# A change to a kernel

A Trainium2 kernel in Tile. Each change is traced through the code before it is run; then its result is given, and at the end why.

## The inputs

From the reference program:

~~~python
D_MODEL = 2048
BATCH = 1
SEQ = 128
DEPTH = 1
DEC_BATCH = 1
DEC_SEQ = 256
PAST_LEN = 128
GRID_W = 64
GLA_HEADS = 4
GLA_DK = 128
GLA_DV = 256
GLA_KEY_WIDTH = GLA_HEADS * GLA_DK
GLA_VAL_WIDTH = GLA_HEADS * GLA_DV
GLA_RANK = 16
GLA_TAU = 16.0
FOURIER_GROUPS = 4
FOURIER_GROUP_DIM = 256
FOURIER_WIDTH = FOURIER_GROUPS * FOURIER_GROUP_DIM
IN_COLS = 2 * GLA_KEY_WIDTH + 2 * GLA_VAL_WIDTH + 2 * GLA_RANK + FOURIER_WIDTH
FFN_HIDDEN = ((8 * D_MODEL + 3 * 256 - 1) // (3 * 256)) * 256
N_MOD = 6
EPS = 1e-6
kernel_name = "hybrid_gla_fnet_diffusion_step"
_drawn_inputs = setup_inputs
def setup_inputs(seed: int = 0) -> dict:
    key = jax.random.key(seed)
    ks = jax.random.split(key, 32)
    f32 = jnp.float32
    nrm = lambda i, shape, s: (jax.random.normal(ks[i], shape, f32) * s)
    gain = lambda i, shape: 1.0 + 0.05 * jax.random.normal(ks[i], shape, f32)
    st_shape = (DEC_BATCH, DEPTH, GLA_HEADS, GLA_DK, GLA_DV)
    return {
        'x_prompt': nrm(0, (BATCH, SEQ, D_MODEL), 1.0),
        'x_sample': nrm(1, (DEC_BATCH, DEC_SEQ, D_MODEL), 1.0),
        'state_gla_fwd': nrm(2, st_shape, 1.0),
        'state_gla_bwd': nrm(3, st_shape, 1.0),
        'c': nrm(4, (DEC_BATCH, D_MODEL), 1.0),
        'c_ctx': nrm(5, (D_MODEL,), 1.0),
        'w_ada': nrm(6, (DEPTH, D_MODEL, N_MOD * D_MODEL), D_MODEL ** -0.5),
        'b_ada': nrm(7, (DEPTH, N_MOD * D_MODEL), 0.02),
        'norm_pre_mix': gain(8, (DEPTH, D_MODEL)),
        'norm_post_mix': gain(9, (DEPTH, D_MODEL)),
        'norm_pre_ffn': gain(10, (DEPTH, D_MODEL)),
        'norm_post_ffn': gain(11, (DEPTH, D_MODEL)),
        'w_in': nrm(12, (DEPTH, D_MODEL, IN_COLS), D_MODEL ** -0.5),
        'w_a2_fwd': nrm(13, (DEPTH, GLA_RANK, GLA_KEY_WIDTH), GLA_RANK ** -0.5),
        'b_a_fwd': nrm(14, (DEPTH, GLA_KEY_WIDTH), 0.1),
        'w_a2_bwd': nrm(15, (DEPTH, GLA_RANK, GLA_KEY_WIDTH), GLA_RANK ** -0.5),
        'b_a_bwd': nrm(16, (DEPTH, GLA_KEY_WIDTH), 0.1),
        'gla_out_norm': gain(17, (DEPTH, GLA_HEADS, GLA_DV)),
        'w_br_gla': nrm(18, (DEPTH, GLA_VAL_WIDTH, D_MODEL), GLA_VAL_WIDTH ** -0.5),
        'w_br_four': nrm(19, (DEPTH, FOURIER_WIDTH, D_MODEL), FOURIER_WIDTH ** -0.5),
        'w_gate': nrm(20, (DEPTH, D_MODEL, 2 * D_MODEL), D_MODEL ** -0.5),
        'b_gate': nrm(21, (DEPTH, 2 * D_MODEL), 0.02),
        'w_out': nrm(22, (DEPTH, D_MODEL, D_MODEL), D_MODEL ** -0.5),
        'w_ffn_gate': nrm(23, (DEPTH, D_MODEL, FFN_HIDDEN), D_MODEL ** -0.5),
        'w_ffn_up': nrm(24, (DEPTH, D_MODEL, FFN_HIDDEN), D_MODEL ** -0.5),
        'w_ffn_down': nrm(25, (DEPTH, FFN_HIDDEN, D_MODEL), FFN_HIDDEN ** -0.5),
    }
def setup_inputs(seed=0):
    import zlib
    import numpy as np
    out = dict(_drawn_inputs(seed))
    spreads = {}
    factors = {'state_gla_fwd': 6.813, 'state_gla_bwd': 6.951, 'gla_out_norm': 3.031, 'b_gate': 8.0}
    for name, (base, spread) in spreads.items():
        noise = np.random.default_rng([zlib.crc32(name.encode()), seed]).standard_normal(out[name].shape)
        drawn = base * np.exp(spread * noise) if base else spread * noise
        out[name] = __import__('jax').numpy.asarray(drawn.astype(out[name].dtype))
    for name, factor in factors.items():
        out[name] = (out[name] * factor).astype(out[name].dtype)
    return out
~~~

## The kernel

This version passes the check below. Parts that the changes do not touch are left out, as marked.

~~~python
import math
from contextlib import ExitStack
import numpy as np
import concourse.bass as bass
import concourse.tile as tile
from concourse import mybir
from concourse._compat import with_exitstack
from concourse.masks import make_identity
F32 = mybir.dt.float32
F32R = mybir.dt.float32r
U32 = mybir.dt.uint32
AF = mybir.ActivationFunctionType
ALU = mybir.AluOpType
PSUM = bass.MemoryType.PSUM
DRAM = bass.MemoryType.DRAM
P = 128
D = 2048
KT = D // P
TC = 128
TL = 256
T = TC + TL
CH = 64
NH = 4
DK = 128
DV = 256
TAU = 16.0
EPS = 1e-6
FF = 5632
FT = FF // P
FC = 4
NFC = FT // FC
# ... lines 32 to 40 stand in the diff
def _constants():
    c = np.zeros((P, NC), np.float32)
    j = np.arange(P)[:, None]
    i = np.arange(P)[None, :]
    same = (j // CH) == (i // CH)
    c[:, 0:128] = (same & (j <= i)) / TAU
# ... lines 47 to 54 stand in the diff
        c[:, C_SELR + 32 * k + k] = 1.0
    ch = np.arange(256)[:, None]
    jj = np.arange(128)[None, :]
    cos = np.cos(2 * np.pi * ((ch * jj) % 256) / 256.0)
    sin = np.sin(2 * np.pi * ((ch * jj) % 256) / 256.0)
    cos2 = cos.copy()
    cos2[:, 0:1] = np.cos(np.pi * ch)
# ... lines 62 to 70 left out
            c[:, base + k * w : base + (k + 1) * w] = m.reshape(kk, P, n).transpose(1, 0, 2).reshape(P, w)
    return c
@with_exitstack
def tile_step(ctx: ExitStack, tc: tile.TileContext, a, o):
    nc = tc.nc
    PE, ACT, DVE, POOL, SP = nc.tensor, nc.scalar, nc.vector, nc.gpsimd, nc.sync
# ... lines 77 to 83 stand in the diff
    spad = const.tile([P, KT, 32], F32, name="spad")
    POOL.memset(spad, 0.0)
    cols = const.tile([P, 6, KT], F32, name="cols_b")
    norms = const.tile([P, 4, KT], F32, name="norms")
    bgate = const.tile([P, 32], F32, name="bgate")
    gnorm = const.tile([P, 8], F32, name="gnorm")
    eps_t = const.tile([P, 1], F32, name="eps_t")
    ones = const.tile([P, P], F32, name="ones")
    POOL.memset(eps_t, EPS)
    POOL.memset(ones, 1.0)
    ident = const.tile([P, P], F32, name="ident")
    make_identity(nc, ident)
    A = {}
    def alloc_A():
        return (
            actp.tile([P, KT, T], F32R, tag="A_hi", name="A_hi"),
            actp.tile([P, KT, T], F32R, tag="A_lo", name="A_lo"),
# ... lines 101 to 107 stand in the diff
        ACT.copy(hi, raw)
        DVE.tensor_sub(lo, raw, hi.bitcast(F32))
        return hi, lo
    def gemm(dst, w, x, kts, n=P, n0=0, k0=0, first=True, last=True):
        for k in range(kts):
            for j, (wi, xi) in enumerate(((0, 0), (0, 1), (1, 0))):
                PE.matmul(
# ... lines 115 to 127 stand in the diff
                nxt[0] += 1
        for gs, body in units:
            body(lambda: ready.pop(0), feed)
    def proj(pool, x, dst):
        def body(take, feed):
            p = pool.tile([P, T], F32, tag="mm", name="pmm")
            for g in range(2):
# ... lines 135 to 149 stand in the diff
        xn = lambda k: xn2[k // 8][:, k % 8, :]
        for q in range(4):
# ... lines 152 to 160 stand in the diff
        ACT.activation(spad[:, :, 0:2], cond, AF.Silu)
# ... lines 162 to 200 stand in the diff
                    op0=ALU.mult, op1=ALU.add,
# ... lines 202 to 229 stand in the diff
        lr = pg.tile([33, T], F32, name="lr")
# ... lines 231 to 236 stand in the diff
                for t in range(3):
                    PE.transpose(kr[:, t, :], kT[:, h, t * P : (t + 1) * P], ident)
                krs = pg.tile([P, 3, P], F32, tag="krs", name="krs")
                ACT.copy(krs, kr)
                yield
                qin, kout, atts, dec, ebs = [], [], [], [], []
                for d in range(2):
                    z = pss.tile([P, 3, P], F32, tag="side", name="z")
                    for t in range(3):
                        c0 = d * 512 + h * P
# ... lines 247 to 258 stand in the diff
                    DVE.tensor_sub(lal, la, lah.bitcast(F32))
                    yield
                    bT = pss.tile([P, T], F32, tag="side", name="bT")
                    for t in range(3):
                        for j, l in enumerate((lah, lal)):
                            PE.matmul(
                                bT[:, t * P : (t + 1) * P], l[:, t, :], tri[:, d * P : (d + 1) * P],
                                start=j == 0, stop=j == 1,
                            )
                    sx = pss.tile([P, 3, P], F32, tag="side", name="sx")
                    for j, l in enumerate((lah, lal)):
# ... lines 270 to 349 stand in the diff
                    yield
            rs = pg.tile([P, 3, 4], F32, name="rs")
            ACT.activation(rs, ss, AF.Sqrt, bias=eps_t[:, 0:1], scale=1.0 / DV)
            DVE.reciprocal(rs, rs)
            for t in range(3):
                for h in range(NH):
                    z = on[:, t, h * DV : (h + 1) * DV]
                    DVE.tensor_scalar_mul(z, z, rs[:, t, h : h + 1])
                yield
        to = lambda dst: proj(psm, hT, dst)
# ... lines 360 to 363 left out
        def gate(i):
            def f(p):
                g = pg.tile([P, T], F32, tag="gz", name="gz", bufs=2)
                ACT.activation(g, p, AF.Identity, bias=bgate[:, i : i + 1])
                SP.dma_start(gates_d[i], g)
            return f
        def gcol(i):
            def f(p):
                g = pg.tile([P, T], F32, tag="gs", name="gs", bufs=2)
                ACT.activation(g, p, AF.Silu)
                g2 = pg.tile([P, T], F32, tag="gs2", name="gs2", bufs=2)
                DVE.tensor_scalar_mul(g2, g, gnorm[:, i : i + 1])
                pt = pss.tile([P, T], F32, tag="side", name="pt")
                for t in range(3):
                    PE.transpose(pt[:, t * P : (t + 1) * P], on[:, t, i * P : (i + 1) * P], ident)
                og = pg.tile([P, T], F32, tag="og", name="og", bufs=2)
                DVE.tensor_mul(og, g2, pt)
                ACT.copy(oT[0][:, i, :], og)
                DVE.tensor_sub(oT[1][:, i, :], og, oT[0][:, i, :].bitcast(F32))
            return f
        win = lambda i: two(a["w_in"], i)
# ... lines 385 to 439 stand in the diff
    )
    with ExitStack() as s:
        pc = s.enter_context(tc.tile_pool(name="pc", bufs=1))
        psm = s.enter_context(tc.tile_pool(name="psmC", bufs=3, space=PSUM))
        pss = s.enter_context(tc.tile_pool(name="pssC", bufs=4, space=PSUM))
        cd = pc.tile([P, NC - C_CSR], F32, name="cd")
        SP.dma_start(cd, a["consts"][:, C_CSR:NC])
# ... lines 447 to 452 left out
                    px = pss.tile([P, 384], F32, tag="side", name="px")
# ... lines 454 to 461 left out
                    pf = pss.tile([P, T], F32, tag="side", name="pf")
# ... lines 463 to 478 left out
            g = pc.tile([P, T], F32, tag="gate", name="gate", bufs=2)
# ... lines 480 to 486 left out
                p = psm.tile([P, T], F32, tag="mm", name="pmm")
# ... lines 488 to 493 left out
        def branch_b(i):
            def body(take, feed):
# ... lines 496 to 499 left out
                p = psm.tile([P, T], F32, tag="mm", name="pmm")
                gemm(p, take(), fT, 8)
                feed()
                y = pc.tile([P, T], F32, tag="yb", name="yb", bufs=2)
                DVE.tensor_mul(y, g, p)
                DVE.tensor_add(y, y, mA[i])
# ... lines 506 to 512 stand in the diff
        ga = lambda i: ([a["w_br_gla"][i]], branch_a(i))
        gb = lambda i: ([a["w_br_four"][i]], branch_b(i))
        df = dft()
        def side():
            while next(df, 1) is None:
                for _ in range(2):
# ... lines 519 to 526 stand in the diff
        rest = []
        for i in range(KT):
            rest.append(gb(i))
            if i + LEAD < KT:
                rest.append(ga(i + LEAD))
        run(rest, ada)
    mT = mg["T"]
    segs = ((0, TC, 0), (TC, T, 1))
# ... lines 535 to 597 stand in the diff
                ACT.activation(sg, p, AF.Silu)
                st["sg"] = sg
            def up_dst(j):
                def dst(p):
                    if "h" not in st:
                        st["h"] = (
# ... lines 604 to 610 stand in the diff
                    DVE.tensor_sub(hl[:, j, :], hf, hh[:, j, :].bitcast(F32))
                return dst
# ... lines 613 to 637 stand in the diff
        sts = [{} for _ in range(NFC)]
        for c in range(NFC + 1):
            if c < NFC:
# ... lines 641 to 661 stand in the diff
    return w.reshape(k // (P * kg), kg, P, m // n, n).transpose(3, 0, 2, 1, 4).reshape(m // n, -1, P, G)
def kernel(**inputs):
    import concourse.bacc as _bacc
    import concourse.tile as _tile
    from concourse import mybir as _mybir
    from concourse.bass_utils import run_bass_kernel_spmd as _run
    x = {k: np.asarray(v) for k, v in inputs.items()}
# ... lines 669 to 686 left out
    a2 = np.zeros((33, 1024), np.float32)
# ... lines 688 to 692 left out
    d["w_gate"] = _tiles(x["w_gate"][0])
    d["w_br_gla"] = _tiles(x["w_br_gla"][0])[:, 0]
    order = np.concatenate([np.arange(128), [128], np.arange(255, 128, -1)])
    order = (np.arange(4)[:, None] * 256 + order[None]).ravel()
    d["w_br_four"] = _tiles(x["w_br_four"][0][order])[:, 0]
    d["w_out"] = _tiles(x["w_out"][0])
    d["w_g"] = _tiles(x["w_ffn_gate"][0])
    d["w_u"] = _tiles(x["w_ffn_up"][0])
# ... lines 701 to 721 left out
~~~

## The check

Each version is built for the chip and then run in the instruction-level simulator with its race detector on. The run must end, and the outputs must be finite and agree with the reference within bounds. A version can fail by a data race, a semaphore race, a deadlock, NaN or inf, wrong values, a read of memory that it has not written, or a refusal by the build. The simulator fills memory that was never written with NaN and refuses most reads of bytes that still belong to an earlier tile. Tile gives a tile its slot at its first write; tiles of one tag take their slots in the order in which the code first writes them, while other ready work may be reordered; a deadlock over slots is found when the kernel is built.

## Change 1, to the kernel above

~~~diff
--- before.py
+++ after.py
@@ -32,9 +32,9 @@
 G = 1024
 C_TRI = 0
 C_MASK = 512
-C_SELS = 768
-C_SELR = 770
-C_CSR = 834
+C_SELS = 640
+C_SELR = C_SELS + 2
+C_CSR = C_SELR + 64
 C_CT = C_CSR + 768
 C_LT = C_CT + 384
 NC = C_LT + 3 * 512
@@ -47,8 +47,9 @@
     c[:, 128:256] = (same & (j >= i)) / TAU
     c[:, 256:384] = (same & (j > i)) / TAU
     c[:, 384:512] = (same & (j < i)) / TAU
-    c[:, C_MASK : C_MASK + 128] = same & (j <= i)
-    c[:, C_MASK + 128 : C_MASK + 256] = same & (j >= i)
+    jc, ic = j % CH, np.arange(CH)[None, :]
+    c[:, C_MASK : C_MASK + CH] = jc <= ic
+    c[:, C_MASK + CH : C_MASK + 2 * CH] = jc >= ic
     r = np.arange(P)
     for k in range(2):
         c[:, C_SELS + k] = (r % 32) == k
@@ -77,7 +78,7 @@
     ctx.enter_context(nc.allow_non_contiguous_dma(reason="small column loads"))
     const = ctx.enter_context(tc.tile_pool(name="const", bufs=1))
     actp = ctx.enter_context(tc.tile_pool(name="actp", bufs=1))
-    wp = ctx.enter_context(tc.tile_pool(name="wp", bufs=3))
+    wp = ctx.enter_context(tc.tile_pool(name="wp", bufs=4))
     dram = ctx.enter_context(tc.tile_pool(name="dram", bufs=1, space=DRAM))
     cond = const.tile([P, KT, 2], F32, name="cond")
     SP.dma_start(cond, a["cond"])
@@ -101,7 +102,7 @@
         )
     hT = alloc_A()
     def prep(src):
-        raw = wp.tile([P, G], F32, tag="raw", name="raw")
+        raw = wp.tile([P, G], F32, tag="raw", name="raw", bufs=2)
         hi = wp.tile([P, G], F32R, tag="whi", name="whi")
         lo = wp.tile([P, G], F32R, tag="wlo", name="wlo")
         SP.dma_start(raw, src)
@@ -115,13 +116,22 @@
                     dst, w[wi][:, k * n + n0 : k * n + n0 + P], x[xi][:, k0 + k, :],
                     start=first and k == 0 and j == 0, stop=last and k == kts - 1 and j == 2,
                 )
-    AHEAD = 2
-    def run(units, side=None, steps=1):
+    AHEAD = 3
+    def paced(gen, rate):
+        due = 0.0
+        while True:
+            due += rate
+            while due >= 1.0:
+                due -= 1.0
+                if next(gen, 1) is not None:
+                    return
+            yield
+    def run(units, side=None):
         srcs = [g for u in units for g in u[0]]
         ready = [prep(g) for g in srcs[:AHEAD]]
         nxt = [len(ready)]
         def feed():
-            for _ in range(steps if side is not None else 0):
+            if side is not None:
                 next(side, None)
             if nxt[0] < len(srcs):
                 ready.append(prep(srcs[nxt[0]]))
@@ -135,15 +145,43 @@
                 gemm(p, take(), x, 8, k0=8 * g, first=g == 0, last=g == 1)
                 feed()
             dst(p)
+        body.dst = dst
         return body
     def two(w, i):
         return [w[i, 0], w[i, 1]]
+    def add_sq(pool, total, src, first):
+        if first:
+            ACT.activation(total, src, AF.Square)
+            return
+        sq = pool.tile([P, T], F32, tag="sq", name="sq")
+        ACT.activation(sq, src, AF.Square)
+        DVE.tensor_add(total, total, sq)
+    def tok_sum(dst, src):
+        for t in range(3):
+            PE.matmul(dst[:, t : t + 1], src[:, t * P : (t + 1) * P], ones[:, 0:1], start=True, stop=True)
+    def rsqrt(dst, src, scale):
+        ACT.activation(dst, src, AF.Sqrt, bias=eps_t[:, 0:1], scale=scale)
+        DVE.reciprocal(dst, dst)
+    def rows(pool, dst, r):
+        dg = pool.tile([P, T], F32, tag="diag", name="diag", bufs=1)
+        for t in range(3):
+            DVE.tensor_scalar_mul(dg[:, t * P : (t + 1) * P], ident, r[:, t : t + 1])
+        PE.matmul(dst, ones, dg, start=True, stop=True)
+    msx = const.tile([P, 3], F32, name="msx")
     vrow = actp.tile([P, 3, 1024], F32, tag="B_hi", name="vrow")
     mods = const.tile([P, 6, KT, 2], F32, name="mods")
     with ExitStack() as s:
         pa = s.enter_context(tc.tile_pool(name="pa", bufs=1))
         pb = s.enter_context(tc.tile_pool(name="pb", bufs=2))
         ps = s.enter_context(tc.tile_pool(name="psA", bufs=1, space=PSUM))
+        cst = pa.tile([P, 66], F32, name="cstA")
+        SP.dma_start(cst, a["consts"][:, C_SELS : C_SELS + 66])
+        SP.dma_start(cols, a["b_ada"])
+        slabs = {}
+        def load_slab(kb):
+            slabs[kb] = pb.tile([P, KT, 256], F32, tag="slab", name="slab", bufs=3)
+            SP.dma_start(slabs[kb], a["w_ada1"][kb])
+        load_slab(0)
         xn2 = (
             actp.tile([P, 8, T], F32, tag="C_hi", name="xn0"), actp.tile([P, 8, T], F32, tag="C_lo", name="xn1"),
         )
@@ -152,9 +190,6 @@
             SP.dma_start(
                 xn2[q // 2][:, 4 * (q % 2) : 4 * (q % 2) + 4, :], a["xT"][:, 4 * q : 4 * q + 4, :],
             )
-        cst = pa.tile([P, 66], F32, name="cstA")
-        SP.dma_start(cst, a["consts"][:, C_SELS : C_SELS + 66])
-        SP.dma_start(cols, a["b_ada"])
         SP.dma_start(norms, a["norms"])
         SP.dma_start(bgate, a["b_gate"])
         SP.dma_start(gnorm, a["gnorm"])
@@ -162,39 +197,58 @@
         bsc1 = const.tile([P, 2, KT], F32, name="bsc1")
         DVE.tensor_scalar_add(bsc1[:, 0, :], cols[:, 1, :], 1.0)
         DVE.tensor_scalar_add(bsc1[:, 1, :], cols[:, 4, :], 1.0)
-        pada = ps.tile([P, 512], F32, name="pada")
+        pv = [ps.tile([P, 512], F32, name=f"pv{i}") for i in range(6)]
+        pgv = ps.tile([P, 2, 256], F32, name="pgv")
+        pmod = ps.tile([P, 2, 4], F32, name="pmod")
+        qs = pa.tile([P, T], F32, name="qsA")
         for k in range(KT):
-            sq = pb.tile([P, T], F32, tag="sq", name="sq", bufs=2)
-            ACT.activation(sq, xn(k), AF.Square)
-            PE.matmul(pada[:, 0:T], ones, sq, start=k == 0, stop=k == KT - 1)
+            add_sq(pb, qs, xn(k), k == 0)
+        tok_sum(pmod[:, 0, 0:3], qs)
+        DVE.tensor_scalar_mul(msx, pmod[:, 0, 0:3], 1.0 / D)
+        r0 = pa.tile([P, 3], F32, name="r0")
+        rsqrt(r0, msx, 1.0)
+        rows(pb, pv[5][:, 0:T], r0)
         rstd = pa.tile([P, T], F32, name="rstdA")
-        ACT.activation(rstd, pada[:, 0:T], AF.Sqrt, bias=eps_t[:, 0:1], scale=1.0 / D)
-        DVE.reciprocal(rstd, rstd)
-        pv = [ps.tile([P, 512], F32, name=f"pv{i}") for i in range(6)]
-        pmod = ps.tile([P, 512], F32, name="pmod")
+        ACT.copy(rstd, pv[5][:, 0:T])
+        def vprod(kb, w):
+            js = ((0, w[0]), (0, w[1]), (1, w[0]))
+            tg = [(t, g) for t in range(3) for g in range(2)]
+            if kb < KT - 1:
+                order = [(j, t, g) for j in range(3) for t, g in tg]
+            else:
+                order = [(j, t, g) for t, g in tg for j in range(3)]
+            for j, t, g in order:
+                x_, w_ = js[j]
+                PE.matmul(
+                    pv[2 * t + g], hT[x_][:, kb, t * P : (t + 1) * P], w_[:, g * 512 : (g + 1) * 512],
+                    start=kb == 0 and j == 0, stop=kb == KT - 1 and j == 2,
+                )
+        prev = None
         for kb in range(KT):
-            slab = pb.tile([P, KT, 256], F32, tag="slab", name="slab", bufs=3)
-            SP.dma_start(slab, a["w_ada1"][kb])
-            wvh, wvl = prep(a["w_v"][kb])
+            if kb:
+                load_slab(kb)
+            slab = slabs.pop(kb)
+            wv = prep(a["w_v"][kb])
             for k in range(KT):
                 q = 32 * (k % 4)
                 PE.matmul(
-                    pada[q : q + 32, 0:256], spad[:, k, :], slab[:, k, :], start=k < 4, stop=k >= KT - 4,
+                    pgv[q : q + 32, kb % 2, :], spad[:, k, :], slab[:, k, :], start=k < 4, stop=k >= KT - 4,
                 )
             ev = pb.tile([P, 256], F32, tag="ev", name="ev")
-            ACT.copy(ev, pada[:, 0:256])
+            ACT.copy(ev, pgv[:, kb % 2, :])
+            pm = pmod[:, kb % 2, :]
             for m in range(2):
                 PE.matmul(
-                    pmod[:, 2 * m : 2 * m + 2], ev[:, m * P : (m + 1) * P], cst[:, 0:2], start=True, stop=True,
+                    pm[:, 2 * m : 2 * m + 2], ev[:, m * P : (m + 1) * P], cst[:, 0:2], start=True, stop=True,
                 )
-            DVE.tensor_scalar_add(mods[:, 0, kb, :], pmod[:, 0:2], cols[:, 0, kb : kb + 1])
+            DVE.tensor_scalar_add(mods[:, 0, kb, :], pm[:, 0:2], cols[:, 0, kb : kb + 1])
             DVE.tensor_scalar(
-                mods[:, 1, kb, :], pmod[:, 2:4], bsc1[:, 0, kb : kb + 1], norms[:, 0, kb : kb + 1],
+                mods[:, 1, kb, :], pm[:, 2:4], bsc1[:, 0, kb : kb + 1], norms[:, 0, kb : kb + 1],
                 op0=ALU.add, op1=ALU.mult,
             )
-            hx = pb.tile([P, T], F32, tag="hx", name="hx", bufs=2)
+            hx = pb.tile([P, T], F32, tag="hx", name="hx")
             DVE.tensor_mul(hx, xn(kb), rstd)
-            hf = pb.tile([P, T], F32, tag="hf", name="hf", bufs=2)
+            hf = pb.tile([P, T], F32, tag="hf", name="hf")
             for lo, hi, c in ((0, TC, 0), (TC, T, 1)):
                 DVE.tensor_scalar(
                     hf[:, lo:hi], hx[:, lo:hi], mods[:, 1, kb, c : c + 1], mods[:, 0, kb, c : c + 1],
@@ -202,28 +256,66 @@
                 )
             ACT.copy(hT[0][:, kb, :], hf)
             DVE.tensor_sub(hT[1][:, kb, :], hf, hT[0][:, kb, :].bitcast(F32))
-            for j, (x_, w_) in enumerate(((0, wvh), (0, wvl), (1, wvh))):
-                for t in range(3):
-                    for g in range(2):
-                        PE.matmul(
-                            pv[2 * t + g], hT[x_][:, kb, t * P : (t + 1) * P], w_[:, g * 512 : (g + 1) * 512],
-                            start=kb == 0 and j == 0, stop=kb == KT - 1 and j == 2,
-                        )
+            if prev is not None:
+                vprod(kb - 1, prev)
+            prev = wv
+        vprod(KT - 1, prev)
         for t in range(3):
             for g in range(2):
-                ACT.copy(vrow[:, t, g * 512 : (g + 1) * 512], pv[2 * t + g])
+                (DVE.tensor_copy if g else ACT.copy)(vrow[:, t, g * 512 : (g + 1) * 512], pv[2 * t + g])
+    selr = const.tile([P, 64], F32, name="selr")
+    SP.dma_start(selr, a["consts"][:, C_SELR : C_SELR + 64])
+    adap = ctx.enter_context(tc.tile_pool(name="adap", bufs=1))
+    psa = {}
+    def ada_rest(todo):
+        for m in todo:
+            for half in range(2):
+                acc = adap.tile([P, 2, 1024], F32, tag="adacc", name="adacc")
+                for k in range(KT):
+                    w = adap.tile([P, 1024], F32, tag="adaw", name="adaw", bufs=2)
+                    SP.dma_start(w, a["w_ada"][m - 2, half, k])
+                    for c in range(2):
+                        if k == 0:
+                            DVE.tensor_scalar_mul(acc[:, c, :], w, spad[:, k, c : c + 1])
+                        else:
+                            DVE.scalar_tensor_tensor(
+                                acc[:, c, :], w, spad[:, k, c : c + 1], acc[:, c, :], op0=ALU.mult, op1=ALU.add,
+                            )
+                    yield
+                pr = psa["p"].tile([P, 256], F32, tag="side", name="pr")
+                for c in range(2):
+                    for j in range(4):
+                        PE.matmul(
+                            pr[32 * j : 32 * j + 32, :], selr[:, 32 * c : 32 * c + 32],
+                            acc[:, c, j * 256 : (j + 1) * 256], start=c == 0, stop=c == 1,
+                        )
+                ev = adap.tile([P, 256], F32, tag="adev", name="adev")
+                ACT.copy(ev, pr)
+                pt = psa["p"].tile([P, 2, P], F32, tag="side", name="ptm")
+                for b in range(2):
+                    PE.transpose(pt[:, b, :], ev[:, b * P : (b + 1) * P], ident)
+                src = pt.rearrange("p b (j r) -> p j b r", r=32)
+                mh = mods[:, m, 8 * half : 8 * half + 8, :]
+                for c in range(2):
+                    DVE.tensor_copy(mh[:, :, c].rearrange("p (j b) -> p j b", b=2), src[:, :, :, c])
+                bc = lambda v: v[:, 8 * half : 8 * half + 8].unsqueeze(2).to_broadcast([P, 8, 2])
+                DVE.tensor_add(mh, mh, bc(bsc1[:, 1, :] if m == 4 else cols[:, m, :]))
+                w1 = {2: 1, 4: 2, 5: 3}.get(m)
+                if w1 is not None:
+                    DVE.tensor_mul(mh, mh, bc(norms[:, w1, :]))
     gates_d = dram.tile([32, P, T], F32, name="gates_d")
     with ExitStack() as s:
         pg = s.enter_context(tc.tile_pool(name="pg", bufs=1))
         psm = s.enter_context(tc.tile_pool(name="psmB", bufs=3, space=PSUM))
         pss = s.enter_context(tc.tile_pool(name="pssB", bufs=5, space=PSUM))
-        cg = pg.tile([P, 768], F32, name="cg")
+        cgt = actp.tile([P, 8, T], F32, tag="C_lo", name="cg")
+        cg = cgt.rearrange("p a b -> p (a b)")[:, 0:768]
         SP.dma_start(cg, a["consts"][:, 0:768])
         tri = pg.tile([P, 512], F32R, name="tri")
         DVE.tensor_copy(tri, cg[:, 0:512])
-        mask = pg.tile([P, 2, P], U32, name="mask")
-        DVE.tensor_copy(mask, cg[:, 512:768].rearrange("p (a b) -> p a b", a=2))
-        a2 = pg.tile([33, 1024], F32, name="a2")
+        mask = pg.tile([P, 2, CH], U32, name="mask")
+        DVE.tensor_copy(mask, cg[:, C_MASK : C_MASK + 2 * CH].rearrange("p (a b) -> p a b", a=2))
+        a2 = cgt.rearrange("p a b -> p (a b)")[0:33, 768:1792]
         SP.dma_start(a2, a["a2"])
         qk = actp.tile([P, 8, T], F32, tag="B_lo", name="qk")
         qT, kT = qk[:, 0:4, :], qk[:, 4:8, :]
@@ -231,6 +323,10 @@
         POOL.memset(lr[32:33, :], 1.0)
         on = actp.tile([P, 3, 1024], F32, tag="C_hi", name="on")
         ss = pg.tile([P, 3, 4], F32, name="ss")
+        psa["p"] = pss
+        ada = paced(ada_rest((2, 3, 4)), 0.65)
+        def hf(c):
+            return slice(64 * (c % 2), 64 * (c % 2) + 64)
         def gla():
             for h in range(NH):
                 kr = pss.tile([P, 3, P], F32, tag="side", name="kr")
@@ -247,12 +343,11 @@
                         PE.matmul(
                             z[:, t, :], lr[0:33, t * P : (t + 1) * P], a2[0:33, c0 : c0 + P], start=True, stop=True,
                         )
-                    e = pg.tile([P, 3, P], F32, tag="e", name="e")
-                    ACT.activation(e, z, AF.Abs)
-                    ACT.activation(e, e, AF.Exp, scale=-1.0)
-                    ACT.activation(e, e, AF.Ln, bias=1.0)
                     la = pg.tile([P, 3, P], F32, tag="la", name="la")
-                    DVE.scalar_tensor_tensor(la, z, 0.0, e, op0=ALU.min, op1=ALU.subtract)
+                    ACT.activation(la, z, AF.Abs)
+                    ACT.activation(la, la, AF.Exp, scale=-1.0)
+                    ACT.activation(la, la, AF.Ln, bias=1.0)
+                    DVE.scalar_tensor_tensor(la, z, 0.0, la, op0=ALU.min, op1=ALU.subtract)
                     lah = pg.tile([P, 3, P], F32R, tag="lah", name="lah")
                     lal = pg.tile([P, 3, P], F32R, tag="lal", name="lal")
                     ACT.copy(lah, la)
@@ -270,80 +365,75 @@
                         PE.matmul(sx, tri[:, (2 + d) * P : (3 + d) * P], l, start=j == 0, stop=j == 1)
                     eb = pg.tile([P, T], F32, tag=f"eb{d}", name="eb")
                     ACT.activation(eb, bT, AF.Exp)
-                    enb = pg.tile([P, T], F32, tag="enb", name="enb")
-                    ACT.activation(enb, bT, AF.Exp, scale=-1.0)
-                    eo = pg.tile([P, 3, P], F32, tag="eo", name="eo")
-                    ACT.activation(eo, sx, AF.Exp)
+                    ki = pg.tile([P, T], F32, tag="ki", name="ki")
+                    ACT.activation(ki, bT, AF.Exp, scale=-1.0)
+                    ko = pg.tile([P, 3, P], F32, tag=f"ko{d}", name="ko")
+                    ACT.activation(ko, sx, AF.Exp)
                     qi = pg.tile([P, T], F32, tag=f"qi{d}", name="qi")
                     DVE.scalar_tensor_tensor(qi, eb, DK**-0.5, qT[:, h, :], op0=ALU.mult, op1=ALU.mult)
-                    ki = pg.tile([P, T], F32, tag="ki", name="ki")
-                    DVE.tensor_mul(ki, enb, kT[:, h, :])
-                    ko = pg.tile([P, 3, P], F32, tag=f"ko{d}", name="ko")
-                    DVE.tensor_mul(ko, eo, krs)
+                    DVE.tensor_mul(ki, ki, kT[:, h, :])
+                    DVE.tensor_mul(ko, ko, krs)
                     yield
-                    at = pss.tile([P, 3, P], F32, tag="side", name="at")
-                    for t in range(3):
-                        PE.matmul(
-                            at[:, t, :], ki[:, t * P : (t + 1) * P], qi[:, t * P : (t + 1) * P], start=True, stop=True,
-                        )
-                    am = pg.tile([P, 3, P], F32, tag=f"am{d}", name="am")
+                    at = pss.tile([P, 3, CH], F32, tag="side", name="at")
+                    for c in range(6):
+                        cs = slice(c * CH, (c + 1) * CH)
+                        PE.matmul(at[hf(c), c // 2, :], ki[:, cs], qi[:, cs], start=True, stop=True)
+                    am = pg.tile([P, 3, CH], F32, tag=f"am{d}", name="am")
                     POOL.memset(am, 0.0)
-                    DVE.copy_predicated(am, mask[:, d : d + 1, :].to_broadcast([P, 3, P]), at)
+                    DVE.copy_predicated(am, mask[:, d : d + 1, :].to_broadcast([P, 3, CH]), at)
                     ebs.append(eb)
                     qin.append(qi)
                     kout.append(ko)
                     atts.append(am)
                     yield
                 DVE.tensor_add(atts[0], atts[0], atts[1])
-                S = [{}, {}]
+                S = [{0: None}, {1: None}]
                 for d in range(2):
-                    for lat in range(2):
-                        order = list(range(2, 6)) if lat else [0, 1]
-                        if d:
-                            order = order[::-1]
-                        cur = None
-                        if lat:
-                            cur = pg.tile([P, DV], F32, tag=f"S{d}{order[0]}", name="S")
-                            SP.dma_start(cur, a["s0"][d, h])
-                        for i, c in enumerate(order):
-                            S[d][c] = cur
-                            if lat and i == 3:
-                                break
-                            t, half = c // 2, 64 * (c % 2)
-                            dl = pss.tile([P, DV], F32, tag="side", name="dl")
+                    pairs = ((0, 1), (2, 3), (4, 5))
+                    if d:
+                        pairs = ((1, 0), (5, 4), (3, 2))
+                    for n, pair in enumerate(pairs):
+                        t = pair[0] // 2
+                        dl = [pss.tile([P, DV], F32, tag="side", name="dl") for _ in range(1 if n == 2 else 2)]
+                        used = pair[: 1 if n == 2 else 2]
+                        for i, c in enumerate(used):
                             PE.matmul(
-                                dl, kout[d][half : half + 64, t, :], vrow[half : half + 64, t, h * DV : (h + 1) * DV],
+                                dl[i], kout[d][hf(c), t, :], vrow[hf(c), t, h * DV : (h + 1) * DV],
                                 start=True, stop=True,
                             )
-                            nm = f"S{d}{order[i + 1]}" if i + 1 < len(order) else f"Sout{d}"
-                            new = pg.tile([P, DV], F32, tag=nm, name="S")
-                            if cur is None:
-                                ACT.copy(new, dl)
+                        if n == 1:
+                            c = pair[0]
+                            S[d][c] = pg.tile([P, DV], F32, tag=f"S{d}{c}", name="S")
+                            SP.dma_start(S[d][c], a["s0"][d, h])
+                        for i, c in enumerate(used):
+                            nxt = pair[1] if i == 0 else pairs[2][0] if n == 1 else "out"
+                            new = pg.tile([P, DV], F32, tag=f"S{d}{nxt}", name="S")
+                            if S[d][c] is None:
+                                ACT.copy(new, dl[i])
                             else:
                                 e0 = c * CH + (0 if d else CH - 1)
                                 DVE.scalar_tensor_tensor(
-                                    new, cur, ebs[d][:, e0 : e0 + 1], dl, op0=ALU.mult, op1=ALU.add,
+                                    new, S[d][c], ebs[d][:, e0 : e0 + 1], dl[i], op0=ALU.mult, op1=ALU.add,
                                 )
-                            cur = new
-                            if i % 2 == 1:
-                                yield
-                        if not lat:
-                            SP.dma_start(o["s"][d, h], cur)
+                            S[d][nxt] = new
                         yield
+                    SP.dma_start(o["s"][d, h], S[d]["out"])
                 for t in range(3):
                     po = pss.tile([P, DV], F32, tag="side", name="po")
-                    for c in (2 * t, 2 * t + 1):
-                        half = 64 * (c % 2)
-                        inter = [d for d in range(2) if S[d][c] is not None]
+                    cc = (2 * t, 2 * t + 1)
+                    for c in cc:
                         PE.matmul(
-                            po[half : half + 64, :], atts[0][:, t, half : half + 64], vrow[:, t, h * DV : (h + 1) * DV],
-                            start=True, stop=not inter,
+                            po[hf(c), :], atts[0][hf(c), t, :], vrow[hf(c), t, h * DV : (h + 1) * DV],
+                            start=True, stop=False,
                         )
-                        for n, d in enumerate(inter):
-                            PE.matmul(
-                                po[half : half + 64, :], qin[d][:, c * CH : (c + 1) * CH], S[d][c],
-                                start=False, stop=n == len(inter) - 1,
-                            )
+                    todo = [(d, c) for d in range(2) for c in cc if S[d][c] is not None]
+                    if t == 0:
+                        todo = todo[::-1]
+                    for n, (d, c) in enumerate(todo):
+                        PE.matmul(
+                            po[hf(c), :], qin[d][:, c * CH : (c + 1) * CH], S[d][c],
+                            start=False, stop=n >= len(todo) - 2,
+                        )
                     ACT.copy(on[:, t, h * DV : (h + 1) * DV], po)
                     junk = pg.tile([P, DV], F32, tag="junk", name="junk")
                     ACT.activation(junk, po, AF.Square, accum_out=ss[:, t, h : h + 1])
@@ -385,55 +475,22 @@
         run([(win(24), to(keep_lr))]
             + [(win(4 + i), to(keep(kT, i))) for i in range(4)]
             + [(win(i), to(keep(qT, i))) for i in range(4)])
-        side = gla()
-        run([(two(a["w_gate"], i), to(gate(i))) for i in range(32)], side, steps=2)
-        for _ in side:
+        gl = gla()
+        def side():
+            while True:
+                x = [next(g, 1) for g in (gl, gl, ada)]
+                if x[0] is not None:
+                    break
+                yield
+            yield from ada
+        run([(two(a["w_gate"], i), to(gate(i))) for i in range(32)], side())
+        for _ in gl:
             pass
         oT = (
             actp.tile([P, 8, T], F32R, tag="B_hi", name="o_hi"),
             actp.tile([P, 8, T], F32R, tag="B_lo", name="o_lo"),
         )
-        run([(win(8 + i), to(gcol(i))) for i in range(8)])
-    selr = const.tile([P, 64], F32, name="selr")
-    SP.dma_start(selr, a["consts"][:, C_SELR : C_SELR + 64])
-    adap = ctx.enter_context(tc.tile_pool(name="adap", bufs=1))
-    psa = {}
-    def ada_rest(todo):
-        for m in todo:
-            for half in range(2):
-                acc = adap.tile([P, 2, 1024], F32, tag="adacc", name="adacc")
-                for k in range(KT):
-                    w = adap.tile([P, 1024], F32, tag="adaw", name="adaw", bufs=2)
-                    SP.dma_start(w, a["w_ada"][m - 2, half, k])
-                    for c in range(2):
-                        if k == 0:
-                            DVE.tensor_scalar_mul(acc[:, c, :], w, spad[:, k, c : c + 1])
-                        else:
-                            DVE.scalar_tensor_tensor(
-                                acc[:, c, :], w, spad[:, k, c : c + 1], acc[:, c, :], op0=ALU.mult, op1=ALU.add,
-                            )
-                    yield
-                pr = psa["p"].tile([P, 256], F32, tag="side", name="pr")
-                for c in range(2):
-                    for j in range(4):
-                        PE.matmul(
-                            pr[32 * j : 32 * j + 32, :], selr[:, 32 * c : 32 * c + 32],
-                            acc[:, c, j * 256 : (j + 1) * 256], start=c == 0, stop=c == 1,
-                        )
-                ev = adap.tile([P, 256], F32, tag="adev", name="adev")
-                ACT.copy(ev, pr)
-                pt = psa["p"].tile([P, 2, P], F32, tag="side", name="ptm")
-                for b in range(2):
-                    PE.transpose(pt[:, b, :], ev[:, b * P : (b + 1) * P], ident)
-                src = pt.rearrange("p b (j r) -> p j b r", r=32)
-                mh = mods[:, m, 8 * half : 8 * half + 8, :]
-                for c in range(2):
-                    DVE.tensor_copy(mh[:, :, c].rearrange("p (j b) -> p j b", b=2), src[:, :, :, c])
-                bc = lambda v: v[:, 8 * half : 8 * half + 8].unsqueeze(2).to_broadcast([P, 8, 2])
-                DVE.tensor_add(mh, mh, bc(bsc1[:, 1, :] if m == 4 else cols[:, m, :]))
-                w1 = {2: 1, 4: 2, 5: 3}.get(m)
-                if w1 is not None:
-                    DVE.tensor_mul(mh, mh, bc(norms[:, w1, :]))
+        run([(win(8 + i), to(gcol(i))) for i in range(8)], ada)
     fT = (
         actp.tile([P, 8, T], F32R, tag="C_hi", name="f_hi"),
         actp.tile([P, 8, T], F32R, tag="C_lo", name="f_lo"),
@@ -506,7 +563,6 @@
                 ACT.copy(m[0][:, i, :], y)
                 DVE.tensor_sub(m[1][:, i, :], y, m[0][:, i, :].bitcast(F32))
             return body
-        ada = ada_rest((2, 3, 4, 5))
         foc = lambda i: proj(psm, hT, lambda p: ACT.copy(foT[:, i, :], p))
         run([(two(a["w_in"], 16 + i), foc(i)) for i in range(8)], ada)
         LEAD = 7
@@ -519,8 +575,7 @@
                     next(df, None)
                 next(ada, None)
                 yield
-            while next(ada, 1) is None:
-                yield
+            yield from ada
         run([ga(i) for i in range(LEAD)], side())
         for _ in df:
             pass
@@ -535,63 +590,75 @@
     def halves(t):
         tl = [actp.tile([P, 8, T], F32, tag=f"{t}_{n}", name=f"{t}{n}") for n in ("hi", "lo")]
         return lambda k: tl[k // 8][:, k % 8, :], tl
-    m32, _ = halves("B")
+    mg32, _ = halves("B")
     x1, x1t = halves("C")
     with ExitStack() as s:
-        pd = s.enter_context(tc.tile_pool(name="pd", bufs=2))
+        pe = s.enter_context(tc.tile_pool(name="pe", bufs=2))
         psm = s.enter_context(tc.tile_pool(name="psmD", bufs=3, space=PSUM))
-        pss = s.enter_context(tc.tile_pool(name="pssD", bufs=2, space=PSUM))
+        psd = s.enter_context(tc.tile_pool(name="psd", bufs=2, space=PSUM))
+        pss = s.enter_context(tc.tile_pool(name="pssD", bufs=1, space=PSUM))
+        psr = s.enter_context(tc.tile_pool(name="psr", bufs=2, space=PSUM))
+        psa["p"] = pss
         for q in range(4):
             SP.dma_start(
                 x1t[q // 2][:, 4 * (q % 2) : 4 * (q % 2) + 4, :], a["xT"][:, 4 * q : 4 * q + 4, :],
             )
-        pst = pss.tile([P, T], F32, tag="stat", name="pst", bufs=1)
-        psa["p"] = pss
+        qs = [pe.tile([P, T], F32, tag=f"qs{n}", name="qs", bufs=1) for n in range(3)]
         def wout(i):
             def dst(p):
-                ACT.copy(m32(i), p)
-                sq = pd.tile([P, T], F32, tag="sq", name="sq")
-                ACT.activation(sq, p, AF.Square)
-                PE.matmul(pst, ones, sq, start=i == 0, stop=i == KT - 1)
+                with ExitStack() as hs:
+                    if i >= KT - 2:
+                        hs.enter_context(tc.high_priority(offset=200))
+                    for lo, hi, c in segs:
+                        ACT.mul(mg32(i)[:, lo:hi], p[:, lo:hi], mods[:, 2, i, c : c + 1])
+                    add_sq(pe, qs[0], p, i == 0)
+                    add_sq(pe, qs[2], mg32(i), i == 0)
+                    if i == 0:
+                        DVE.tensor_mul(qs[1], mg32(i), x1(i))
+                    else:
+                        pr = pe.tile([P, T], F32, tag="sg", name="pr")
+                        DVE.tensor_mul(pr, mg32(i), x1(i))
+                        DVE.tensor_add(qs[1], qs[1], pr)
             return dst
-        run([(two(a["w_out"], i), proj(psm, mT, wout(i))) for i in range(KT)], ada, steps=2)
-        r1 = pd.tile([P, T], F32, name="r1")
-        ACT.activation(r1, pst, AF.Sqrt, bias=eps_t[:, 0:1], scale=1.0 / D)
-        DVE.reciprocal(r1, r1)
-        pst2 = pss.tile([P, T], F32, tag="stat2", name="pst2", bufs=1)
-        for k in range(KT):
-            y = pd.tile([P, T], F32, tag="y", name="y")
-            DVE.tensor_mul(y, m32(k), r1)
+        def stats():
+            pst = pss.tile([P, 16], F32, tag="side", name="pst")
+            for n in range(3):
+                tok_sum(pst[:, 4 * n : 4 * n + 3], qs[n])
+            r = pe.tile([P, 2, 3], F32, name="r12", bufs=1)
+            rsqrt(r[:, 0, :], pst[:, 0:3], 1.0 / D)
+            rr = pe.tile([P, 2, T], F32, tag="rr", name="rr", bufs=1)
+            prow = psr.tile([P, T], F32, tag="prow", name="prow")
+            rows(pe, prow, r[:, 0, :])
+            ACT.copy(rr[:, 0, :], prow)
+            u = pe.tile([P, 2, 3], F32, name="u12", bufs=1)
+            DVE.scalar_tensor_tensor(u[:, 0, :], pst[:, 8:11], 0.5, r[:, 0, :], op0=ALU.mult, op1=ALU.mult)
+            DVE.tensor_add(u[:, 0, :], u[:, 0, :], pst[:, 4:7])
+            DVE.scalar_tensor_tensor(u[:, 1, :], u[:, 0, :], 2.0 / D, r[:, 0, :], op0=ALU.mult, op1=ALU.mult)
+            DVE.tensor_add(u[:, 1, :], u[:, 1, :], msx)
+            rsqrt(r[:, 1, :], u[:, 1, :], 1.0)
+            prow = psr.tile([P, T], F32, tag="prow", name="prow")
+            rows(pe, prow, r[:, 1, :])
+            ACT.copy(rr[:, 1, :], prow)
+            return rr
+        def chain(k, rr, h2):
+            t1 = pe.tile([P, T], F32, tag="t1", name="t1", bufs=3)
+            (DVE if k in (0, 5, 10) else POOL).tensor_mul(t1, mg32(k), rr[:, 0, :])
+            DVE.tensor_add(x1(k), t1, x1(k))
+            z = pe.tile([P, T], F32, tag="hf", name="z", bufs=3)
             for lo, hi, c in segs:
                 DVE.scalar_tensor_tensor(
-                    x1(k)[:, lo:hi], y[:, lo:hi], mods[:, 2, k, c : c + 1], x1(k)[:, lo:hi], op0=ALU.mult, op1=ALU.add,
+                    z[:, lo:hi], x1(k)[:, lo:hi], mods[:, 4, k, c : c + 1], rr[:, 1, lo:hi], op0=ALU.mult, op1=ALU.mult,
                 )
-            sq = pd.tile([P, T], F32, tag="sq", name="sq")
-            ACT.activation(sq, x1(k), AF.Square)
-            PE.matmul(pst2, ones, sq, start=k == 0, stop=k == KT - 1)
-        r2 = pd.tile([P, T], F32, name="r2")
-        ACT.activation(r2, pst2, AF.Sqrt, bias=eps_t[:, 0:1], scale=1.0 / D)
-        DVE.reciprocal(r2, r2)
-        h2 = alloc_A()
-        for k in range(KT):
-            y = pd.tile([P, T], F32, tag="y", name="y")
-            DVE.tensor_mul(y, x1(k), r2)
-            hf = pd.tile([P, T], F32, tag="hf", name="hf")
+                ACT.activation(h2[0][:, k, lo:hi], z[:, lo:hi], AF.Identity, bias=mods[:, 3, k, c : c + 1])
             for lo, hi, c in segs:
-                DVE.tensor_scalar(
-                    hf[:, lo:hi], y[:, lo:hi], mods[:, 4, k, c : c + 1], mods[:, 3, k, c : c + 1],
-                    op0=ALU.mult, op1=ALU.add,
+                DVE.scalar_tensor_tensor(
+                    h2[1][:, k, lo:hi], z[:, lo:hi], mods[:, 3, k, c : c + 1], h2[0][:, k, lo:hi].bitcast(F32),
+                    op0=ALU.add, op1=ALU.subtract,
                 )
-            ACT.copy(h2[0][:, k, :], hf)
-            DVE.tensor_sub(h2[1][:, k, :], hf, h2[0][:, k, :].bitcast(F32))
-    with ExitStack() as s:
-        pe = s.enter_context(tc.tile_pool(name="pe", bufs=2))
-        psg = s.enter_context(tc.tile_pool(name="psg", bufs=3, space=PSUM))
-        pss = s.enter_context(tc.tile_pool(name="pssE", bufs=1, space=PSUM))
-        acc, _ = halves("B")
-        psa["p"] = pss
-        pst = pss.tile([P, T], F32, tag="stat", name="pstE")
+        wunits = [(two(a["w_out"], i), proj(psm, mT, wout(i))) for i in range(KT)]
         units = []
+        B = {}
+        h2 = []
         def gu_units(c, st):
             def gate_dst(p):
                 sg = pe.tile([P, T], F32, tag="sg", name="sg")
@@ -604,7 +671,7 @@
                             pe.tile([P, FC, T], F32R, tag="hid_hi", name="hid_hi"),
                             pe.tile([P, FC, T], F32R, tag="hid_lo", name="hid_lo"),
                         )
-                    hf = pe.tile([P, T], F32, tag="hf", name="hfE")
+                    hf = pe.tile([P, T], F32, tag="hf", name="hfE", bufs=3)
                     DVE.tensor_mul(hf, st["sg"], p)
                     hh, hl = st["h"]
                     ACT.copy(hh[:, j, :], hf)
@@ -613,25 +680,32 @@
             out = []
             for j in range(FC):
                 f = c * FC + j
-                out.append((two(a["w_g"], f), proj(psg, h2, gate_dst)))
-                out.append((two(a["w_u"], f), proj(psg, h2, up_dst(j))))
+                out.append((two(a["w_g"], f), proj(psm, h2, gate_dst)))
+                out.append((two(a["w_u"], f), proj(psm, h2, up_dst(j))))
             return out
         def down_units(c, st):
             def body_of(i):
                 def body(take, feed):
                     w = take()
                     for q in range(2):
-                        p = psg.tile([P, T], F32, tag="dn", name="pdn")
+                        p = psd.tile([P, T], F32, tag="dn", name="pdn")
                         gemm(p, w, st["h"], FC, n=2 * P, n0=q * P)
                         k = 2 * i + q
+                        if not B:
+                            B["acc"], _ = halves("B")
+                        acc = B["acc"]
                         if c == 0:
                             ACT.copy(acc(k), p)
+                        elif c < NFC - 1:
+                            DVE.tensor_add(acc(k), acc(k), p)
                         else:
-                            DVE.tensor_add(acc(k), acc(k), p)
-                        if c == NFC - 1:
-                            sq = pe.tile([P, T], F32, tag="sq", name="sqE")
-                            ACT.activation(sq, acc(k), AF.Square)
-                            PE.matmul(pst, ones, sq, start=k == 0, stop=k == KT - 1)
+                            f = pe.tile([P, T], F32, tag="hf", name="ff", bufs=3)
+                            DVE.tensor_add(f, acc(k), p)
+                            if k == 0:
+                                B["qs"] = pe.tile([P, T], F32, tag="qs0", name="qsE", bufs=1)
+                            add_sq(pe, B["qs"], f, k == 0)
+                            for lo, hi, cd in segs:
+                                ACT.mul(acc(k)[:, lo:hi], f[:, lo:hi], mods[:, 5, k, cd : cd + 1])
                     feed()
                 return body
             return [([a["w_d"][c, i]], body_of(i)) for i in range(8)]
@@ -641,21 +715,44 @@
                 units += gu_units(c, sts[c])
             if c > 0:
                 units += down_units(c - 1, sts[c - 1])
-        run(units, ada)
-        for _ in ada:
+        head = units[:3]
+        def first_body(take, feed):
+            with tc.high_priority(offset=150):
+                rr = stats()
+            h2.extend(alloc_A())
+            ps3 = [psm.tile([P, T], F32, tag="mm", name="pmm") for _ in head]
+            for g in range(2):
+                for k in range(8):
+                    chain(8 * g + k, rr, h2)
+                for p in ps3:
+                    gemm(p, take(), h2, 8, k0=8 * g, first=g == 0, last=g == 1)
+                    feed()
+            for p, u in zip(ps3, head):
+                u[1].dst(p)
+        def side():
+            yield from ada
+            yield from paced(ada_rest((5,)), 0.16)
+        sd = side()
+        run(wunits + [([u[0][g] for g in range(2) for u in head], first_body)] + units[3:], sd)
+        for _ in sd:
             pass
-        r3 = pe.tile([P, T], F32, name="r3", bufs=1)
-        ACT.activation(r3, pst, AF.Sqrt, bias=eps_t[:, 0:1], scale=1.0 / D)
-        DVE.reciprocal(r3, r3)
-        for k in range(KT):
-            y = pe.tile([P, T], F32, tag="hf", name="yE")
-            DVE.tensor_mul(y, acc(k), r3)
-            for lo, hi, c in segs:
-                DVE.scalar_tensor_tensor(
-                    x1(k)[:, lo:hi], y[:, lo:hi], mods[:, 5, k, c : c + 1], x1(k)[:, lo:hi], op0=ALU.mult, op1=ALU.add,
-                )
-            if k % 4 == 3:
-                SP.dma_start(o["yT"][:, k - 3 : k + 1, :], x1t[k // 8][:, k % 8 - 3 : k % 8 + 1, :])
+        acc = B["acc"]
+        pst = pss.tile([P, 4], F32, tag="side", name="pstE")
+        tok_sum(pst[:, 0:3], B["qs"])
+        r3 = pe.tile([P, 3], F32, name="r3", bufs=1)
+        rsqrt(r3, pst[:, 0:3], 1.0 / D)
+        prow = psr.tile([P, T], F32, tag="prow", name="prowE")
+        rows(pe, prow, r3)
+        rr = pe.tile([P, T], F32, tag="rr", name="rrE", bufs=1)
+        ACT.copy(rr, prow)
+        for k2 in range(KT // 2):
+            eng, tag = (POOL, "t1") if k2 in (1, 4, 6) else (DVE, "hf")
+            for k in (2 * k2, 2 * k2 + 1):
+                y = pe.tile([P, T], F32, tag=tag, name="yE", bufs=3)
+                eng.tensor_mul(y, acc(k), rr)
+                eng.tensor_add(x1(k), x1(k), y)
+            k = 2 * k2
+            SP.dma_start(o["yT"][:, k : k + 2, :], x1t[k // 8][:, k % 8 : k % 8 + 2, :])
 def _tiles(w, n=P):
     k, m = w.shape
     kg = G // n
~~~

### Trace

1. The diff in order.
- Constants: the mask shrinks to 2×64 columns and `C_SELS`, `C_SELR`, `C_CSR` move to 640, 642, 706.
- `wp`: four slots, `raw` two, `AHEAD = 3`; new `paced`; `steps` removed.
- New helpers `add_sq`, `tok_sum`, `rsqrt`, `rows`, and a new tile `msx`.
- Phase A: the first slab loads early, `pgv` and `pmod` have two halves, `vprod` trails by one `kb`.
- `ada_rest` moves ahead of phase B; `cg` and `a2` move into tag `C_lo`.
- `gla`: 64-wide `at`/`am`, pairs of `dl`, a new `po` order.
- B and C: `side()` uses `yield from ada`; `ada` covers m = 2, 3, 4.
- Phases D and E merge: `stats`, `chain`, `first_body`, PSUM pools of 3+2+1+2 banks, m = 5 paced at 0.16.

2. Constants. `cg` takes columns 0:768; the mask reads 512:640. `cst` takes 640:706 and `selr` takes 642:706. Host writes use the same names. In `cgt` (3072 floats per partition) `a2` occupies 768:1792 on 33 partitions, exactly what the z matmul reads. The indices agree.

3. Do the weight rings jam? At most three preps are ready and one is in use, against four `whi`/`wlo` slots. `first_body` takes g0 of three units, then g1 of three, matching its source list, with a feed after each take. In phase A only `prev` and the new pair are live. No jam.

4. Phase A PSUM: six `pv`, one `pgv` (2×256 floats, 2 KiB), one `pmod`, so eight banks. Does `start` on one half of `pgv` damage the other? The Trainium skill's PSUM page says the first matmul of a group clears written-bits, not data, and the group in the other half has ended. `pv[5]` serves the `rows` product before kb 0 starts it afresh. Closed.

5. Space in phase A, bytes per partition, small tiles counted generously as if rounded up to 128. actp 98304; wp 8192+16384+16384 = 40960; const 5504; pb 49152+3072+1536+2048+3072+3072 = 61952; pa 3584. Sum 210304, under about 208 KiB. Phase D: 98304+40960+5504, adap 17408, pe 49152 plus 384, so 211712. Phase B with the printed `pg` tiles comes to about 210560. All fit, narrowly.

6. `po`. The intra matmuls contract rows 0:64 into partitions 0:64, then rows 64:128 into 64:128. Do two row tiles meet in one bank? The Trainium skill ties the collision to bank and quadrant; these two use different quadrants. `start` therefore clears only each one's own half. At t = 1, `todo` has (0,2),(0,3),(1,2),(1,3), and the last two carry `stop`, one per half. At t = 0 two entries both stop. Sound.

7. State chain. For d = 0: S01, S0out from chunks 0 and 1; S02 by DMA, then S03, S04, S05. For d = 1 the first pair is (1,0), then (5,4), (3,2). S01 and S10 are copied from `dl[0]` alone; each later new state reads the preceding chunk's state, already written. Sound.

8. `stats`. The mean square of x + r·mg is msx + (2/D)·r·(Σmg·x + 0.5·r·Σmg²). Columns 4:7 hold the cross term and 8:11 the square. The formula agrees.

9. `chain` reads `mods[:, 4, k, c : c + 1]` and `mods[:, 3, k, c : c + 1]`. Who writes them? Only `ada_rest`, through `ada = paced(ada_rest((2, 3, 4)), 0.65)`. It yields 3·2·16 = 96 times, so 97 inner steps finish it, about 150 calls. Feeds before `first_body`: gates 64, `win(8+i)` 16, foc 16, lead 7, rest 25, `w_out` 32, in all 160. By count alone the work would finish in time, if the generator stays alive throughout.

10. Does it stay alive? The gates run receives a fresh `side()`. While `gl` lives, each call does two `gl` steps and one `ada` step. Yields of `gla`: 1 + 6 + 6 + 3 = 16 per head, 64, plus three at the end, about 67, so `gl` ends near call 34 of 64. `side` then breaks and enters `yield from ada`. After 64 feeds `ada` has made about 42 inner steps and is not exhausted, so `side` is suspended inside the delegation.

11. When `run` returns, its `side` argument and the `feed` closure are dropped; no other name holds that generator. Python closes a suspended generator on disposal, and closing one that is inside `yield from` also closes the delegate. `ada` is therefore closed at that point. The removed loop in phase C, `while next(ada, 1) is None: yield`, had no such link.

12. The effect on the rest. `run([(win(8 + i), ...)], ada)` calls `next(side, None)` on a closed generator: nothing, no error. The same holds for foc, the lead units and `run(rest, ada)`. In D, `yield from ada` returns at once and only m = 5 runs.

13. What had been written in about 42 steps? m = 2 needs step 33, so both halves are done and `wout` is served. m = 3 half 0 needs step 49, half 1 step 65, m = 4 steps 81 and 97. Neither m = 3 nor m = 4 ever reaches its `DVE.tensor_copy(mh...)`. No other line writes `mods[:, 3]` or `mods[:, 4]`; phase A writes only indices 0 and 1.

14. The first reader is `chain(0, rr, h2)`: its `DVE.scalar_tensor_tensor` into `z` takes `mods[:, 4, 0, 0:1]` as scalar, then the activation takes `mods[:, 3, 0, 0:1]` as bias. `mods` has its own bytes in `const`, so no earlier tile's data lies there; the simulator holds NaN. Any later NaN in `h2` follows from this read.

15. Remaining places. m = 5 needs 33 inner steps, about 207 calls at 0.16, and more than 260 feeds precede the last down group. `pss` in D has one `side` slot used in sequence: `pr` is copied before `ptm`, and `pst` comes later. `POOL.tensor_mul` touches SBUF only. The line setting `psa["p"]` in phase C is left out, and nothing depends on it once `ada` is closed.

16. Weighing: the space sums are narrow but fit, and `po` closes by quadrant. The closed generator is certain on every schedule, since it happens while the kernel is being traced. The forecast is a read of never-written `mods` entries in `chain`, with NaN as its consequence.

Verdict before the run: it reads memory that it has not written, or goes out of bounds (chance of passing: 5 in 100).

### Result

The version read memory that it had not written, or went out of bounds.

~~~text
RuntimeError: Attempt to read data for sbuf tensor mods_87 (id: 19) accessed memory that's uninitialized
~~~

## Trying a fix

Steps 10 to 14 hold: `mods_87` (id 19) is the `mods` tile, whose indices 3 and 4 stay unwritten once phase B's dropped `side()` closes `ada`. Phase C's `side()` delegates likewise before `run(rest, ada)`, so both need the undelegated loop. `sd` stays named and is drained.

~~~diff
--- before.py
+++ after.py
@@ -483,5 +483,6 @@
                     break
                 yield
-            yield from ada
+            while next(ada, 1) is None:
+                yield
         run([(two(a["w_gate"], i), to(gate(i))) for i in range(32)], side())
         for _ in gl:
@@ -576,5 +577,6 @@
                 next(ada, None)
                 yield
-            yield from ada
+            while next(ada, 1) is None:
+                yield
         run([ga(i) for i in range(LEAD)], side())
         for _ in df:
~~~

Disposal of either wrapper now leaves `ada` open. Its 97 inner steps need 150 calls at 0.65, and about 160 precede `chain`, a margin of ten. No tile size changes. The resumed work adds `pr` and `ptm` to the `side` slots of B, C and D, one after the other, with phase C's `psa["p"]` likely set in a left-out line. The remaining risk is a second fault in the merged phase D and E, which the first read stopped short of. Chance of passing: 84 in 100.

The patched version passed the check.

The run confirms that the patched version passes the check in the simulator; it was not run on a chip. The patch cures the fault: `ada` survives both dropped wrappers, so its remaining writes are emitted, and it takes back nothing of the change but phase B's and phase C's `yield from ada`. The two hunks ran only together. The statement that both wrappers need the undelegated loop goes further than the printed lines. Phase C's `side()` reaches `yield from ada` only if `df` runs out within the lead run's seven calls, and `dft` is in left-out lines. If `side()` does reach it in that run, the second hunk is needed too, since the lead run ends after 103 feeds; if not, that hunk is only a safeguard. The remark on phase C's `psa["p"]` guesses at a left-out line, and the pass is consistent with it.

## Why change 1 failed

The deciding rule is Python's, applied to the code: disposal of a generator suspended in `yield from` closes its delegate, while one suspended in a plain `yield` leaves a generator that it merely advances open. Before the change, the gates run was given `gla()` itself and the lead run's `side()` used that plain loop, which leaves `ada` open. A chip would be harmed by the failing version: the emitted program holds no write of those entries, so it would use whatever SBUF held.

The trace in hindsight. Steps 11 and 13 decided it, and they hold. Step 15 says that `pst` comes after `pr`: that holds for `pstE`, but the `pst` of `stats()` is written after 32 feeds of `sd`, while the first `pr` of m = 5 needs step 17, call 107 at 0.16. The single slot is still used in sequence, so the conclusion stands. Recounted: 16 yields per head plus 3 make 67. The call that breaks also enters the delegation, so 64 feeds make 65 `ada` calls and 42 inner steps; 97 steps need 150 calls, reached by feed 149 of about 160. The space sums 210304 and 211712 come out. The patched version's pass shows that the build accepts the space and that `po` and the state chain give values within the bounds in the simulator, with those lines unchanged.

To carry over. When a shared Python generator that emits instructions is moved under `yield from` inside a throwaway generator, check whether the outer one is dropped before exhaustion, because closing it closes the shared one and later `next(gen, default)` calls skip the remaining writes silently.
